# A change to a kernel

A Trainium2 kernel in raw Bass. Each change is traced through the code before it is run; then its result is given, and at the end why.

## The inputs

From the reference program:

~~~python
D_MODEL = 2048
BATCH = 1
SEQ = 256
DEPTH = 1
HEAD_DIM = 128
N_HEADS = D_MODEL // HEAD_DIM
N_FOX_HEADS = N_HEADS // 2
N_NSA_HEADS = N_HEADS - N_FOX_HEADS
NSA_GROUP = 4
NSA_KV_HEADS = N_NSA_HEADS // NSA_GROUP
D_MIX = (N_FOX_HEADS + N_NSA_HEADS) * HEAD_DIM
CMP_BLOCK = 32
CMP_STRIDE = 16
SLC_BLOCK = 64
SLC_TOPK = 16
WINDOW = 512
Q_BLOCK = 128
D_FF = -(-8 * D_MODEL // (3 * 256)) * 256
RMS_EPS = 1e-6
NEG_INF = -1e30
FORCE_SCORE = 1e9
FOX_W = N_FOX_HEADS * HEAD_DIM
NSA_W = N_NSA_HEADS * HEAD_DIM
KV_W = NSA_KV_HEADS * HEAD_DIM
IN_SPLITS = (FOX_W, FOX_W, FOX_W, N_FOX_HEADS, NSA_W, KV_W, KV_W, KV_W, KV_W, KV_W, KV_W, 3 * N_NSA_HEADS)
IN_WIDTH = sum(IN_SPLITS)
N_ATTN_HEADS = 8
ATTN_WIDTH = N_ATTN_HEADS * HEAD_DIM
N_CONV_GROUPS = 8
CONV_CH = N_CONV_GROUPS * HEAD_DIM
MIX_WIDTH = ATTN_WIDTH + CONV_CH
IN_COLS = 3 * ATTN_WIDTH + 2 * CONV_CH
CONV_K = 31
MOBA_BLOCK = 256
MOBA_TOPK = 3
Q_CHUNK = 128
N_MOD = 6
LN_EPS = 1e-5
NEG_INF_2 = -1e30
def setup_inputs(seed=0):
    out = dict(first_inputs(seed))
    for name, value in second_inputs(seed + 1).items():
        if name != "x":
            out[name + "_2"] = value
    return out
def setup_inputs(seed=0):
    import zlib
    import numpy as np
    out = dict(_drawn_inputs(seed))
    spreads = {}
    factors = {'attn_norm': 4.545,
     'fox_q_norm': 8.0,
     'fox_k_norm': 8.0,
     'nsa_q_norm': 8.0,
     'cmp_k_norm': 8.0,
     'slc_k_norm': 8.0,
     'win_k_norm': 8.0,
     'cmp_pos_k': 28.553,
     'cmp_pos_v': 7.786,
     'ffn_norm': 3.858,
     'mix_pre_g_2': 8.0,
     'mix_post_g_2': 181.127,
     'conv_b_2': 57.04,
     'conv_ln_g_2': 171.843,
     'conv_ln_b_2': 179.377,
     'ffn_pre_g_2': 182.105,
     'ffn_post_g_2': 200.0}
    for name, (base, spread) in spreads.items():
        noise = np.random.default_rng([zlib.crc32(name.encode()), seed]).standard_normal(out[name].shape)
        drawn = base * np.exp(spread * noise) if base else spread * noise
        out[name] = __import__('jax').numpy.asarray(drawn.astype(out[name].dtype))
    for name, factor in factors.items():
        out[name] = (out[name] * factor).astype(out[name].dtype)
    return out
~~~

## The kernel

This version passes the check below. Parts that the changes do not touch are left out, as marked.

~~~python
def build_two_blocks(nc, io, out):
    import concourse.bass as bass
    from concourse import mybir
    from contextlib import ExitStack
    F32, F32R = mybir.dt.float32, mybir.dt.float32r
    ACT = mybir.ActivationFunctionType
    ALU = mybir.AluOpType
    AX = mybir.AxisListType
    P = 128
    T, D = io["x"].shape[1], io["x"].shape[2]
    TT = T // P
    KD = D // P
    FF = io["w_gate"].shape[2]
    HD = io["fox_q_norm"].shape[1]
    FOX_H = io["fox_forget_bias"].shape[1]
    NSA_H, NSA_G = 8, 2
    HPG = NSA_H // NSA_G
    CW = 512
    HPC = CW // HD
    KPU = 2
    NU = KD // KPU
    RAW_SLOTS, SPLIT_SLOTS = 4, 4
    SCALE = HD ** -0.5
    CMP_STRIDE, CMP_BLOCK = 16, io["cmp_pos_k"].shape[1]
    N_CMP = T // CMP_STRIDE - 1
    CONV_K, CONV_CH = io["conv_w_2"].shape[1], io["conv_w_2"].shape[2]
    CONV_G = CONV_CH // P
# ... lines 28 to 33 left out
    def at(base, r, stride):
        return base if r is None else r * stride + base
    pos = {"C": 0, "U": 0, "R": 0, "A": 0}
    pending = []
    def chunk(w, n0, st, prev=None, k0=0, nu=NU, n_step=0, ada=None, **more):
# ... lines 39 to 50 left out
    o_qn = o_ff + FOX_H
    o_kv = o_qn + NSA_H * HD
# ... lines 53 to 61 stand in the diff
        S_IN1.append(chunk("w_in", n0, "act", prev))
# ... lines 63 to 71 stand in the diff
    def ada_pair(kind, col, dst, step=0, n=1):
        b = ada_blk[0]
        ada_blk[0] += n
        return [dict(kind=kind, col=col, dst=dst, blk=b, half=h, step=step) for h in range(2)]
# ... lines 76 to 84 left out
    S_OUT1, prev = out_pairs("w_out", "x", None,
# ... lines 86 to 88 left out
    def ffn(tag, dst, ada_list, f):
        steps, prev, pair0 = [], None, f * (FF // CW)
# ... lines 91 to 94 left out
        for g, n in enumerate(groups):
# ... lines 96 to 135 left out
            kc = 4 * n
# ... lines 137 to 155 left out
    IN2 = [(3 * 1024, ("keep_a", 0)), (4 * 1024, ("glu", 0)), (3 * 1024 + CW, ("keep_a", 1)),
           (4 * 1024 + CW, ("glu", 1)),
           (0, ("plain", "mq", 0)), (CW, ("plain", "mq", 4)), (2 * CW, ("plain", "mk", 0)),
           (3 * CW, ("plain", "mk", 4)), (4 * CW, ("value", "mv", 0)), (5 * CW, ("value", "mv", 4))]
    S_IN2 = []
    prev = None
# ... lines 162 to 168 stand in the diff
        cv = []
        if CONV_A <= i < CONV_B:
# ... lines 171 to 176 left out
        prev = cons
    LAST2 = prev
    S_OUT2, LAST_OUT2 = out_pairs("w_out_2", "y", None, [ada_pair("row", 2 * D + 3 * CW, 3 * CW), None], "mix2")
    S_FFN2, LAST_FFN2 = ffn("_2", "y", [("row2", 5 * D + q * CW, q * CW) for q in range(4)], 1)
    C_IN1, C_IN2 = len(S_IN1), S_IN2[0]["C"]
# ... lines 182 to 187 left out
    def note(steps, last):
        for s in steps:
            for trip in range(s.get("loop", 1)):
                for c in s.get("body", [s]):
                    p = c["prev"]
                    C = c["C"] + 2 * trip
# ... lines 194 to 203 left out
    for C in range(len(consumer_of)):
# ... lines 205 to 210 left out
    JOBS = []
    for h in range(FOX_H):
        JOBS.append(dict(q="fq", k="fk", v="fv", h=h, kv=h, o=h, chunk=h, first=True, last=True, gate=None,
                         table="mask", decay=True, cmp=False))
# ... lines 215 to 218 left out
    N_JOB1, N_OUT_1 = len(JOBS), FOX_H + NSA_H
    for h in range(8):
        JOBS.append(dict(q="mq", k="mk", v="mv", h=h, kv=h, o=N_OUT_1 + h, chunk=h, first=True, last=True,
                         gate=None, table="mask2", decay=False, cmp=False))
    top = ExitStack()
    with top:
        def sb(name, shape, dt=F32, scope=None, side=None):
            kw = {"side": side} if side else {}
            return (scope or top).enter_context(nc.sbuf_tensor(name, shape, dt, **kw))
# ... lines 228 to 238 left out
        ones = sb("ones", [P, P])
        consts = sb("consts", [P, 4])
        cols = sb("cols", [P, P])
# ... lines 242 to 247 left out
        c_act = sb("c_act", [P, KD])
# ... lines 249 to 251 left out
        rstd = sb("rstd", [P, 6, TT])
# ... lines 253 to 259 stand in the diff
        right.close()
        right = ExitStack()
        rows0 = sb("rows0", [P, P], F32, right, "right")
        rows1 = sb("rows1", [2 * CMP_BLOCK, P], F32, right, "right")
        conv_rows = sb("conv_rows", [CONV_K, CONV_CH], F32, right, "right")
# ... lines 265 to 267 left out
        blk_k = sb("blk_k", [P, CMP_BLOCK, 64], F32, right, "right")
        blk_v = sb("blk_v", [P, CMP_BLOCK, 64], F32, right, "right")
# ... lines 270 to 287 left out
        A = ExitStack()
# ... lines 289 to 291 left out
        vals = {n: sb(n, [P, TT, k, HD], F32, A) for n, k in (("fv", FOX_H), ("vs", NSA_G), ("vw", NSA_G))}
        ws = sb("ws", [P, KD, 2, N_SMALL], F32R, A)
        small = sb("small", [P, TT, N_SMALL], F32, A)
        forget_bias = sb("forget_bias", [P, FOX_H], F32, A)
# ... lines 296 to 316 left out
        B = ExitStack()
        gate_row1 = sb("gate_row1", [P, D], F32, B)
        ada_raw = sb("ada_raw", [P, 2, KPU, CW], F32, B)
        ada_acc = sb("ada_acc", [P, CW], F32, B)
# ... lines 321 to 327 left out
        convT = sb("convT", [P, CONV_G, T], F32, Cs)
# ... lines 329 to 339 left out
        bank = [top.enter_context(nc.psum_tensor(f"bank{i}", [P, CW], F32)) for i in range(8)]
        def acc(C):
            return [bank[2 * (C % 2)], bank[2 * (C % 2) + 1]]
        TURN = [bank[4], bank[5]]
        MISC = [bank[6], bank[7]]
# ... lines 345 to 347 left out
        params_loaded, small_loaded = sem("params_loaded"), sem("small_loaded")
        x_loaded = [sem(f"x_loaded{t}") for t in range(TT)]
        tables_made = sem("tables_made")
        cols_turned, cols_ready = sem("cols_turned"), sem("cols_ready")
        c_ready = sem("c_ready")
# ... lines 353 to 358 left out
        ws_split_hi, ws_split, small_mm, small_out = (sem("ws_split_hi"), sem("ws_split"), sem("small_mm"),
                                                      sem("small_out"))
# ... lines 361 to 366 left out
        ada_bias_loaded, ada_used, ada_summed, ada_out = (sem("ada_bias_loaded"), sem("ada_used"),
                                                          sem("ada_summed"), sem("ada_out"))
        gate_loaded = sem("gate_loaded")
        blk_zero, blk_ready, cmp_used = sem("blk_zero"), sem("blk_ready"), sem("cmp_used")
# ... lines 371 to 379 left out
        o_hi, o_lo = sem("o_hi"), sem("o_lo")
        uT_zero, conv_pool, conv_dve = sem("uT_zero"), sem("conv_pool"), sem("conv_dve")
        ln_sum, ln_d, ln_sq, ln_var, ln_std, ln_y, ln_silu, ln_hi, ln_lo = (
            sem("ln_sum"), sem("ln_d"), sem("ln_sq"), sem("ln_var"), sem("ln_std"), sem("ln_y"), sem("ln_silu"),
            sem("ln_hi"), sem("ln_lo"))
# ... lines 385 to 388 left out
        def wait_read(eng, C, r=None):
            key, value = READ[C]
            eng.wait_ge(READ_SEM[key], at(value, r, 2))
        ROWS0 = [(io["attn_norm"][0].rearrange("(k p) -> k p", p=P), 0, KD),
                 (io["ffn_norm"][0].rearrange("(k p) -> k p", p=P), 16, KD),
                 (io["mix_pre_g_2"][0].rearrange("(k p) -> k p", p=P), 32, KD),
                 (io["ffn_pre_g_2"][0].rearrange("(k p) -> k p", p=P), 48, KD),
                 (io["c_2"][0].rearrange("(k p) -> k p", p=P), 64, KD),
                 (io["fox_q_norm"], 80, 1), (io["fox_k_norm"], 81, 1), (io["nsa_q_norm"], 82, 1),
# ... lines 398 to 425 left out
        def run(steps, eng, do):
            for s in steps:
                if "loop" in s:
                    with eng.Fori(0, s["loop"]) as r:
                        for c in s["body"]:
                            do(c, r)
                else:
                    do(s, None)
        @block.sync
        def _(sp):
            for t in range(TT):
                sp.dma_start(x_res[:, t, :], io["x"][0, t * P:(t + 1) * P, :]).then_inc(x_loaded[t], 16)
# ... lines 438 to 443 stand in the diff
                    return
                if R_CMP <= R < R_CMP + N_CMPU:
                    sp.wait_ge(cmp_used, R - R_CMP + 1)
                else:
                    sp.wait_ge(lo_done, at((R if R < R_CMP else R - N_CMPU) + 1, r, stride))
            def ada_load(c, r, i):
                a = c["ada"]
                unit = a["A"] + i
                if unit >= 2:
                    sp.wait_ge(ada_used, at(2 * (unit - 1), r, 16))
                k = a["half"] * 8 + 2 * i
                n0 = at(a["col"], r, a["step"])
# ... lines 456 to 464 stand in the diff
                    slot_free(R, r, 2 * c["nu"])
                    k = c["k0"] + KPU * u
                    n0 = at(c["n0"], r, c["n_step"])
                    sp.dma_start(raw[:, R % RAW_SLOTS], W[c["w"]][:, k:k + KPU, bass.ds(n0, CW)]).then_inc(
                        raw_loaded[R % RAW_SLOTS], 16)
                    if c["ada"] and u in (1, 2, 5, 6)[:4]:
                        ada_load(c, r, (1, 2, 5, 6).index(u))
                if c["ada"] and c["nu"] < 7:
                    ada_load(c, r, 3)
            run(S_IN1, sp, load)
            for j in range(N_CMPU):
                R = R_CMP + j
                slot_free(R, None, 0)
                src = io["cmp_w_k" if j < 4 else "cmp_w_v"][0].rearrange("l d e -> d l e")
                l0 = 8 * (j % 4)
                sp.dma_start(raw[:, R % RAW_SLOTS].rearrange("p a n -> p (a n)").rearrange("p (l e) -> p l e", e=HD),
                             src[:, l0:l0 + 8, :]).then_inc(raw_loaded[R % RAW_SLOTS], 16)
            c0 = S_OUT1[0]
            for u in range(RAW_SLOTS):
                slot_free(c0["R"] + u, None, 0)
# ... lines 485 to 492 stand in the diff
                        R = c["R"] + u
                        if u >= RAW_SLOTS:
                            slot_free(R, r, 0)
# ... lines 496 to 503 stand in the diff
            run(S_FFN1, sp, load)
            run(S_IN2, sp, load)
            run(S_OUT2, sp, load)
            sp.wait_ge(o_lo, N_OUT_1 + 8)
            sp.wait_ge(ln_lo, 1)
            sp.dma_start(gate_row2[:, :], io["ffn_post_g_2"][0].partition_broadcast(P)).then_inc(gate_loaded, 16)
            run(S_FFN2, sp, load)
            for t in range(TT):
                for h in range(2):
                    sp.wait_ge(x_updated, 4 * (TT + t) + 2 * h + 2)
                    sp.dma_start(out[0, t * P:(t + 1) * P, h * D // 2:(h + 1) * D // 2],
                                 x_res[:, t, h * D // 2:(h + 1) * D // 2]).then_inc(out_stored, 16)
            sp.wait_ge(out_stored, 16 * 2 * TT)
        @block.gpsimd
        def _(pool):
            n = [0]
            def link(ins):
                n[0] += 1
                ins.then_inc(chain_p, 1)
                pool.wait_ge(chain_p, n[0])
# ... lines 524 to 546 left out
            for h in range(NSA_H):
                slope = 2.0 ** (-8.0 * (h + 1) / NSA_H)
# ... lines 549 to 554 stand in the diff
            pool.memset(vcmp[:, :, :], 0.0).then_inc(tables_made, 1)
            pool.wait_ge(parts_used, U_CMP)
            for blk in (blk_k, blk_v):
                pads = blk[:, :, :].rearrange("p l (g n) -> p l g n", g=NSA_G)[:, :, :, N_CMP:]
                pool.memset(pads, 0.0).then_inc(blk_zero, 1)
            pool.wait_ge(o_lo, N_OUT_1)
# ... lines 561 to 565 left out
            pool.wait_ge(turn_out_a, TURNS.index(("glu", 0)) + 1)
            pool.wait_ge(turn_out_d, TURNS.index(("glu", 0)) + 1)
            for k in range(CONV_K):
                for g in CONV_POOL:
                    t0 = CONV_CUT if g == CONV_POOL[-1] else 0
                    src = uT[:, g, k + t0:k + T]
# ... lines 572 to 583 left out
        def _(pe):
# ... lines 585 to 658 left out
            def gemm(c, r, before=lambda u: None, after=lambda u: None):
                hi, lo = (act_hi, act_lo) if c["st"] == "act" else (mid_hi, mid_lo)
                C, nu = c["C"], c["nu"]
                A_ = acc(C)
                for u in range(nu):
# ... lines 664 to 674 stand in the diff
                    U = c["U"] + u
                    pe.wait_ge(lo_done, at(U + 1, r, 2 * nu))
# ... lines 677 to 691 left out
                    if c is S_IN1[SMALL_OUT + 2] and u == 3:
                        pe.wait_ge(lf_d, 2)
                        pe.wait_ge(tables_made, 2)
                        o = MISC[0][0:FOX_H, 0:T]
                        pe.matmul(o, lf[:, 5, 0, :], upper[:, :], start=True, stop=False)
                        pe.matmul(MISC[0][0:FOX_H, P:T], lf[:, 5, 1, :], upper[:, 0:P], start=False,
                                  stop=True).then_inc(lf_cum, 1)
# ... lines 699 to 716 stand in the diff
                    b, s = JOBS[j], bank[j % 2]
# ... lines 718 to 738 left out
                def values(j):
# ... lines 740 to 748 left out
                    if b["cmp"]:
                        pe.wait_ge(cmp_pT_out, 1)
                        r0 = 32 * (b["h"] % 4)
# ... lines 752 to 765 left out
            wait_read(pe, C_IN1 - 2)
            wait_read(pe, C_IN1 - 1)
            pe.wait_ge(decay_ready, 1)
# ... lines 769 to 778 stand in the diff
                        w = raw[:, R % RAW_SLOTS].rearrange("p a n -> p (a n)")
                        for l in range(8):
                            ins = pe.matmul(MISC[kind][0:64, 0:HD], blk[:, 8 * j + l, :], w[:, l * HD:(l + 1) * HD],
                                            start=(j + l == 0), stop=(j == 3 and l == 7))
                        ins.then_inc(cmp_used, 1)
                if i == 3:
                    pe.wait_ge(kc_n, 1)
                    pe.transpose(MISC[0][:, T:T + 64], kcn[:, :], ident[0:64, 0:64]).then_inc(kc_turned, 1)
                if i == 4:
                    pe.wait_ge(kc_ready, 1)
                    pe.wait_ge(vc_ready, 1)
                    for h in range(NSA_H):
                        for t in range(TT):
                            g = h // HPG
                            c0 = (t * NSA_H + h) * 32
                            ins = pe.matmul(MISC[1][:, c0:c0 + 32], heads["nq"][:, h, t * P:(t + 1) * P],
                                            kcmpT[:, 32 * g:32 * g + 32], start=True, stop=True)
                    ins.then_inc(cmp_scored, 1)
                if i == 8:
                    pe.wait_ge(cmp_p, 1)
                    for hh in range(2):
                        for t in range(TT):
                            src = cmp_prob[:, t * NSA_H + hh * 4:t * NSA_H + hh * 4 + 4, :].rearrange(
                                "p h n -> p (h n)")
                            ins = pe.transpose(MISC[0][:, (hh * TT + t) * P:(hh * TT + t + 1) * P], src, ident[:, :])
                    ins.then_inc(cmp_pT, 1)
# ... lines 805 to 812 left out
            run(S_IN2[1:], pe, gemm)
            consume(LAST2, LAST_C["in2"], None)
            flush_acc(LAST_C["in2"])
# ... lines 816 to 829 stand in the diff
                                        stop=(g == CONV_G - 1))
                    ins.then_inc(ln_var, 1)
            attend(N_JOB1, len(JOBS), cost2, prob2, probT2, layer_norm)
# ... lines 833 to 836 left out
        def _(act):
            chain = [0]
            def link(ins):
# ... lines 840 to 852 stand in the diff
                n_sq[0] += 1
                act.wait_ge(ss_act, n_sq[0])
            def root(i):
                act.wait_ge(ms_ready, i + 1)
                act.activation(std[:, i, :], mean_sq[:, i, :], ACT.Sqrt, bias=consts[:, 0:1],
                               scale=1.0 / D).then_inc(std_ready, 1)
            def rows(i, i_stat):
# ... lines 860 to 863 left out
                act.activation(ysb[:, i % 2, 0:KPU * P], x_res[:, 0, j * KPU * P:(j + 1) * KPU * P], ACT.Copy,
                               scale=rstd[:, i_stat, 0:1]).then_inc(xn_ready_a, 1)
            def first_split(c, n, i_stat):
# ... lines 867 to 871 left out
                def before(u):
# ... lines 873 to 879 left out
            def pre(prev, C, r):
# ... lines 881 to 923 left out
                elif kind in ("normed", "kv"):
# ... lines 925 to 935 left out
                    act.activation(head_std[:, :], head_ss[:, :], ACT.Sqrt, bias=consts[:, 0:1],
                                   scale=1.0 / HD).then_inc(head_std_ready, 1)
            def post(prev, C, r):
                if prev is None or prev[0] in ("value", "keep_a", "add", "gate"):
                    return
                if prev[0] == "up":
                    q = prev[1]
                    k0 = at(prev[2], r, 4)
                    for t in range(TT):
                        act.wait_ge(h_turned, at(2 * q + t + 1, r, 2))
                        act.activation(mid_hi[:, bass.ds(k0, 4), t * P:(t + 1) * P],
                                       TURN[t][:, :].rearrange("p (k t) -> p k t", t=P), ACT.Copy).then_inc(
                            mid_hi_done, 1)
                    return
# ... lines 950 to 957 stand in the diff
                    if U >= SPLIT_SLOTS:
                        act.wait_ge(parts_used, at(U - SPLIT_SLOTS + 1, r, 2 * c["nu"]))
                    act.activation(w_hi[:, U % SPLIT_SLOTS].rearrange("p k n -> p (k n)"),
# ... lines 961 to 972 stand in the diff
                        for t, c0, n in ((0, 0, P), (1, P, T)):
# ... lines 974 to 976 left out
                            act.activation(prob[:, i % 2, c0:c0 + n], cost[:, i % 2, c0:c0 + n], ACT.Exp,
                                           bias=row_min[:, i % 2, t:t + 1], scale=-1.0,
# ... lines 979 to 991 left out
            act.wait_ge(tables_made, 1)
# ... lines 993 to 995 left out
                    square(0, t, q, x_res[:, t, q * CW:(q + 1) * CW])
# ... lines 997 to 1004 stand in the diff
            pre(LAST1, C_IN1, None)
            post(LAST1, C_IN1, None)
            def compressed(i):
                if i == 2:
                    act.wait_ge(cmp_used, 4)
                    link(act.activation(kcn[:, :], MISC[0][0:64, 0:HD], ACT.Square, accum_out=kc_ss[:, 0:1]))
                    act.activation(kc_ss[:, 1:2], kc_ss[:, 0:1], ACT.Sqrt, bias=consts[0:64, 0:1],
                                   scale=1.0 / HD).then_inc(kc_std, 1)
                if i == 6:
                    act.wait_ge(cmp_shift, 1)
                    act.activation(cmp_prob[:, :, :], cmp_cost[:, :, :], ACT.Exp, scale=-1.0).then_inc(cmp_exp, 1)
                if i == 9:
# ... lines 1017 to 1024 stand in the diff
            run(S_FFN1[1:], act, split)
            pre(LAST_FFN1, LAST_C["ffn1"], None)
            root(2)
            first_split(S_IN2[0], 2, 2)
            run(S_IN2[1:], act, split)
            act.wait_ge(parts_used, LAST_U["in2"])
# ... lines 1031 to 1051 stand in the diff
            for t in range(TT):
                for q in range(D // CW):
# ... lines 1054 to 1061 left out
        def _(dve):
            chain = [0]
            def link(ins):
                chain[0] += 1
                ins.then_inc(chain_d, 1)
                dve.wait_ge(chain_d, chain[0])
# ... lines 1068 to 1160 left out
            def post(prev, C, r):
                if prev is None or prev[0] in ("value", "keep_a", "add", "gate"):
                    return
                if prev[0] == "up":
                    q = prev[1]
                    k0 = at(prev[2], r, 4)
                    for t in range(TT):
                        dve.wait_ge(mid_hi_done, at(2 * q + t + 1, r, 2))
                        dve.tensor_tensor(mid_lo[:, bass.ds(k0, 4), t * P:(t + 1) * P],
                                          TURN[t][:, :].rearrange("p (k t) -> p k t", t=P),
                                          mid_hi[:, bass.ds(k0, 4), t * P:(t + 1) * P].bitcast(F32),
                                          ALU.subtract).then_inc(mid_lo_done, 1)
                    return
                dve.wait_ge(turned, TURNS.index(prev) + 1)
                keep(dve, prev, 1, lambda o, s, g: dve.tensor_scalar(o, s, g, None, ALU.mult), turn_out_d)
            conv_n, conv_at = [0], {}
            def conv_step(k, g):
# ... lines 1178 to 1184 left out
                src, wk, o = uT[:, g, k:k + n], conv_w_cols[:, g, k:k + 1], convT[:, g, 0:n]
# ... lines 1186 to 1191 left out
            def ada_step(c, r, i):
                a = c["ada"]
                unit = a["A"] + i
                dve.wait_ge(ada_loaded[unit % 2], at(16 * (unit // 2 + 1), r, 64))
                for kk in range(KPU):
                    k = a["half"] * 8 + 2 * i + kk
                    w = ada_raw[:, unit % 2, kk, :]
                    cc = c_act[:, k:k + 1]
# ... lines 1200 to 1206 stand in the diff
                    ins.then_inc(ada_used, 1)
            def ada_keep(a, r):
                dve.wait_ge(ada_summed, at(a["blk"] + 1, r, 1))
                if a["kind"] == "col":
                    j0 = a["dst"]
                    dve.tensor_copy(mod_cols[:, bass.ds(at(j0, r, 4), 4)], MISC[0][:, 0:4]).then_inc(ada_out, 1)
                else:
# ... lines 1214 to 1223 stand in the diff
                    if U >= SPLIT_SLOTS:
                        dve.wait_ge(parts_used, at(U - SPLIT_SLOTS + 1, r, 2 * nu))
                    dve.tensor_tensor(w_lo[:, U % SPLIT_SLOTS].rearrange("p k n -> p (k n)"),
                                      raw[:, R % RAW_SLOTS].rearrange("p k n -> p (k n)"),
                                      w_hi[:, U % SPLIT_SLOTS].bitcast(F32).rearrange("p k n -> p (k n)"),
                                      ALU.subtract).then_inc(lo_done, 1)
                    after(u)
                    for _ in range(-(-len(conv) // (nu - u))):
# ... lines 1232 to 1239 stand in the diff
                        dve.wait_ge(small_mm, 1)
# ... lines 1241 to 1249 stand in the diff
                        dve.scalar_tensor_tensor(lf[:, 1], lf[:, 0], -1.0, lf[:, 0], ALU.mult, ALU.max).then_inc(lf_d, 1)
                        link(dve.tensor_scalar(lf[:, 4], lf[:, 0], 0.0, None, ALU.min))
                    if c is S_IN1[SMALL_OUT + 2] and u == 1:
# ... lines 1253 to 1255 left out
                        link(dve.tensor_scalar(gate_e[:, :, :], gate_e[:, :, :], 1.0, None, ALU.add))
                        dve.reciprocal(gates[:, :, :], gate_e[:, :, :]).then_inc(gates_ready, 1)
                        dve.tensor_scalar(minus_eye[:, :], ident[0:FOX_H, 0:FOX_H], -1.0, None, ALU.mult)
# ... lines 1259 to 1267 stand in the diff
                        b = JOBS[i]
# ... lines 1269 to 1302 left out
            dve.tensor_copy(cols[:, 0:110], MISC[0][:, 0:110]).then_inc(cols_ready, 1)
            dve.tensor_copy(pos_cols[:, :], MISC[0][:, 128:192])
            dve.tensor_copy(conv_w_cols[:, :, 0:CONV_K],
                            MISC[1][:, 0:32 * CONV_G].rearrange("p (g k) -> p g k", k=32)[:, :, 0:CONV_K]).then_inc(
                cols_ready, 1)
            dve.wait_ge(cols_ready, 2)
# ... lines 1309 to 1311 left out
            dve.wait_ge(tables_made, 1)
            mean_root(0)
            dve.wait_ge(ws_split_hi, 1)
            dve.tensor_tensor(ws[:, :, 1, :], w_small[:, :, :], ws[:, :, 0, :].bitcast(F32), ALU.subtract).then_inc(
# ... lines 1316 to 1328 stand in the diff
                                "p (n l) -> p l n", l=CMP_STRIDE)
                            pc = pos_cols[:, kind * CMP_BLOCK + 16 * j:kind * CMP_BLOCK + 16 * j + 16]
# ... lines 1331 to 1336 stand in the diff
                    dve.tensor_scalar(kcn[:, :], MISC[0][0:64, 0:HD], kc_ss[:, 2:3], None, ALU.mult).then_inc(kc_n, 1)
                if i == 3:
                    dve.wait_ge(cmp_used, 8)
                    dve.wait_ge(tables_made, 2)
# ... lines 1341 to 1345 left out
                    dve.tensor_scalar(kcmpT[:, :], MISC[0][:, T:T + 64], cols[:, 83:84], None, ALU.mult).then_inc(
# ... lines 1347 to 1355 left out
                if i == 7:
# ... lines 1357 to 1363 left out
                    link(dve.tensor_tensor(cmp_min[:, :].rearrange("p (t h) -> p t h", t=TT),
                                           cmp_min[:, :].rearrange("p (t h) -> p t h", t=TT),
                                           gates[:, :, :].rearrange("p t (h b) -> p t h b", b=3)[:, :, :, 0], ALU.mult))
# ... lines 1367 to 1376 stand in the diff
                if kept:
# ... lines 1378 to 1393 left out
            run(S_IN2[1:], dve, split)
            dve.wait_ge(parts_used, LAST_U["in2"])
# ... lines 1396 to 1408 stand in the diff
                                      conv_rs[:, :].unsqueeze(1).to_broadcast([P, CONV_G, T]),
                                      ALU.mult).then_inc(ln_y, 1)
                if i == N_JOB1 + 10:
                    dve.wait_ge(ln_hi, 1)
                    dve.tensor_tensor(mid_lo[:, CONV_G:, :], convT[:, :, :], mid_hi[:, CONV_G:, :].bitcast(F32),
# ... lines 1414 to 1420 stand in the diff
            mean_root(4)
            dve.wait_ge(gate_loaded, 32)
# ... lines 1423 to 1433 left out
def kernel(**inputs):
# ... lines 1435 to 1439 left out
    arrays, io = {}, {}
    for name in INPUTS:
        a = np.ascontiguousarray(inputs[name])
        arrays[f"in_{name}"] = a
        io[name] = nc.dram_tensor(f"in_{name}", a.shape, mybir.dt.from_np(a.dtype), kind="ExternalInput").ap()
# ... lines 1445 to 1449 left out
~~~

## The check

Each version is built for the chip and then run in the instruction-level simulator with its race detector on. The run must end, and the outputs must be finite and agree with the reference within bounds. A version can fail by a data race, a semaphore race, a deadlock, NaN or inf, wrong values, a read of memory that it has not written, or a refusal by the build. The simulator fills memory that was never written with NaN and refuses most reads of bytes that still belong to an earlier tile.

## Change 1, to the kernel above

~~~diff
--- before.py
+++ after.py
@@ -53,9 +53,10 @@
     o_gt = o_kv + 6 * NSA_G * HD
     N_SMALL = FOX_H + 3 * NSA_H
     IN1 = [(0, ("normed", "fq", 0)), (CW, ("normed", "fq", 4)), (2 * CW, ("normed", "fk", 0)),
-           (3 * CW, ("normed", "fk", 4)), (4 * CW, ("value", "fv", 0)), (5 * CW, ("value", "fv", 4)),
+           (3 * CW, ("normed", "fk", 4)), (4 * CW, ("value", "fv", 0)),
            (o_qn, ("normed", "nq", 0)), (o_qn + CW, ("normed", "nq", 4)), (o_kv, ("plain", "kcvc", 0)),
-           (o_kv + CW, ("kv", "ks", 0)), (o_kv + 2 * CW, ("kv", "kw", 0))]
+           (o_kv + CW, ("kv", "ks", 0)), (o_kv + 2 * CW, ("kv", "kw", 0)),
+           (5 * CW, ("value", "fv", 4))]
     S_IN1 = []
     prev = None
     for n0, cons in IN1:
@@ -63,9 +64,10 @@
         prev = cons
     LAST1 = prev
     SMALL_OUT = 5
-    assert IN1[SMALL_OUT - 1][1][0] == IN1[SMALL_OUT][1][0] == "value"
+    assert IN1[SMALL_OUT - 1][1][0] == "value"
     R_CMP = pos["R"]
     N_CMPU = 2 * 4
+    EARLY = 3
     pos["R"] += N_CMPU
     U_CMP = pos["U"]
     ada_blk = [0]
@@ -162,7 +164,7 @@
     CONV_POOL = [1, 2, 3]
     CONV_DVE = [g for g in range(CONV_G) if g not in CONV_POOL]
     CONV_A, CONV_B = 3, 5
-    CONV_CUT = 64
+    CONV_CUT = 128
     early = [(k, g) for k in range(CONV_K) for g in CONV_DVE + CONV_POOL[-1:] if g < 4]
     late = [(k, g) for k in range(CONV_K) for g in CONV_DVE if g >= 4]
     for i, (n0, cons) in enumerate(IN2):
@@ -253,7 +255,7 @@
         head_ss = sb("head_ss", [P, TT * HPC])
         head_std = sb("head_std", [P, TT * HPC])
         head_rstd = sb("head_rstd", [P, TT * HPC])
-        ada_bias = sb("ada_bias", [1, CW])
+        ada_bias = sb("ada_bias", [P, CW])
         right = ExitStack()
         act_hi = sb("act_hi", [P, KD, T], F32R, right, "right")
         act_lo = sb("act_lo", [P, KD, T], F32R, right, "right")
@@ -438,6 +440,13 @@
             sp.dma_start(w_small[:, :, 0:FOX_H], W["w_in"][:, :, o_ff:o_ff + FOX_H]).then_inc(small_loaded, 16)
             sp.dma_start(w_small[:, :, FOX_H:N_SMALL], W["w_in"][:, :, o_gt:o_gt + 3 * NSA_H]).then_inc(
                 small_loaded, 16)
+            for src, r0, k in ROWS0:
+                sp.dma_start(rows0[r0:r0 + k, :], src).then_inc(params_loaded, 16)
+            sp.dma_start(rows1[0:CMP_BLOCK, :], io["cmp_pos_k"][0]).then_inc(params_loaded, 16)
+            sp.dma_start(rows1[CMP_BLOCK:, :], io["cmp_pos_v"][0]).then_inc(params_loaded, 16)
+            sp.dma_start(conv_rows[:, :], io["conv_w_2"][0]).then_inc(params_loaded, 16)
+            sp.dma_start(forget_bias[:, :], io["fox_forget_bias"][0].partition_broadcast(P)).then_inc(
+                params_loaded, 16)
             def slot_free(R, r, stride):
                 R -= RAW_SLOTS
                 if R < 0:
@@ -456,9 +465,9 @@
                 sp.dma_start(ada_raw[:, unit % 2], W["ada_w_2"][:, k:k + KPU, bass.ds(n0, CW)]).then_inc(
                     ada_loaded[unit % 2], 16)
                 if a["half"] == 0 and i == 0:
-                    if a["blk"] >= 1:
-                        sp.wait_ge(ada_summed, at(a["blk"], r, 1))
-                    sp.dma_start(ada_bias[:, :], io["ada_b_2"][0:1, bass.ds(n0, CW)]).then_inc(ada_bias_loaded, 16)
+                    if unit < 2:
+                        sp.wait_ge(tables_made, 2)
+                    sp.dma_start(ada_bias[0:1, :], io["ada_b_2"][0:1, bass.ds(n0, CW)]).then_inc(ada_bias_loaded, 16)
             def load(c, r):
                 for u in range(c["nu"]):
                     R = c["R"] + u
@@ -485,8 +494,6 @@
                 sp.dma_start(raw[:, (c0["R"] + u) % RAW_SLOTS],
                              W["w_out"][:, KPU * u:KPU * u + KPU, 0:CW]).then_inc(
                     raw_loaded[(c0["R"] + u) % RAW_SLOTS], 16)
-            sp.wait_ge(o_lo, N_OUT_1)
-            sp.dma_start(gate_row1[:, :], io["mix_post_g_2"][0].partition_broadcast(P)).then_inc(gate_loaded, 16)
             def load_out1(c, r):
                 if c is c0:
                     for u in range(c["nu"]):
@@ -496,8 +503,12 @@
                             sp.dma_start(raw[:, R % RAW_SLOTS],
                                          W["w_out"][:, KPU * u:KPU * u + KPU, 0:CW]).then_inc(
                                 raw_loaded[R % RAW_SLOTS], 16)
+                        if u == 0:
+                            sp.wait_ge(o_lo, N_OUT_1)
                         if u in (1, 2, 5, 6):
                             ada_load(c, r, (1, 2, 5, 6).index(u))
+                    sp.dma_start(gate_row1[:, :], io["mix_post_g_2"][0].partition_broadcast(P)).then_inc(
+                        gate_loaded, 16)
                 else:
                     load(c, r)
             run(S_OUT1, sp, load_out1)
@@ -549,6 +560,7 @@
                 link(pool.tensor_scalar(cmp_tab[:, :, h, :], cmp_tab[:, :, h, :], slope, None, ALU.mult))
             link(pool.affine_select(out=cmp_tab[:, :, :, :], in_=cmp_tab[:, :, :, :], pattern=pat,
                                     compare_op=ALU.is_ge, fill=BIG, base=base, channel_multiplier=1))
+            pool.memset(ada_bias[:, :], 0.0)
             link(pool.memset(cmp_ok[:, :, :], 1.0))
             link(pool.affine_select(out=cmp_ok[:, :, :], in_=cmp_ok[:, :, :], pattern=[pat[0], pat[2]],
                                     compare_op=ALU.is_ge, fill=0.0, base=base, channel_multiplier=1))
@@ -664,11 +676,12 @@
                     if u == 0:
                         if C >= 2:
                             wait_read(pe, C - 2, r)
-                        if c.get("first") == "mix1":
-                            pe.wait_ge(o_lo, N_OUT_1)
-                        if c.get("first") == "mix2":
-                            pe.wait_ge(o_lo, N_OUT_1 + 8)
-                            pe.wait_ge(ln_lo, 1)
+                    if c.get("first") == "mix1":
+                        pe.wait_ge(o_lo, KPU * (u + 1))
+                    if c.get("first") == "mix2" and u < NU - CONV_G // KPU:
+                        pe.wait_ge(o_lo, N_OUT_1 + KPU * (u + 1))
+                    if c.get("first") == "mix2" and u == NU - CONV_G // KPU:
+                        pe.wait_ge(ln_lo, 1)
                     if c.get("first") == "ffn":
                         pe.wait_ge(mid_lo_done, 2 * (c["pairs"] - (0 if u >= nu - 2 else 1)))
                     before(u)
@@ -699,18 +712,14 @@
                     a = c["ada"]
                     if a and a["half"] == 1 and u == 5:
                         pe.wait_ge(ada_used, at(2 * (a["A"] + 4), r, 16))
-                        pe.wait_ge(ada_bias_loaded, at(16 * (a["blk"] + 1), r, 16))
                         if a["blk"] >= 1:
                             pe.wait_ge(ada_out, at(a["blk"], r, 1))
                         if a["kind"] == "col":
                             for j in range(4):
-                                pe.matmul(MISC[0][:, j:j + 1], ada_acc[:, j * P:(j + 1) * P], ones[:, 0:1],
-                                          start=True, stop=False)
-                                ins = pe.matmul(MISC[0][:, j:j + 1], ada_bias[0:1, j * P:(j + 1) * P],
-                                                ones[0:1, 0:1], start=False, stop=True)
+                                ins = pe.matmul(MISC[0][:, j:j + 1], ada_acc[:, j * P:(j + 1) * P], ones[:, 0:1],
+                                                start=True, stop=True)
                         else:
-                            pe.matmul(MISC[0][:, :], ones[:, :], ada_acc[:, :], start=True, stop=False)
-                            ins = pe.matmul(MISC[0][:, :], ones[0:1, :], ada_bias[0:1, :], start=False, stop=True)
+                            ins = pe.matmul(MISC[0][:, :], ones[:, :], ada_acc[:, :], start=True, stop=True)
                         ins.then_inc(ada_summed, 1)
             def attend(j0, j1, cost, prob, probT, hook=lambda i: None):
                 def scores(j):
@@ -769,10 +778,10 @@
             pe.wait_ge(turn_out_a, len(IN1) - 2)
             pe.wait_ge(turn_out_d, len(IN1) - 2)
             def compressed(i):
-                if i in (1, 2):
-                    kind, blk = i - 1, (blk_k, blk_v)[i - 1]
-                    pe.wait_ge(blk_zero, i)
-                    pe.wait_ge(blk_ready, i)
+                if i in (0, 1):
+                    kind, blk = i, (blk_k, blk_v)[i]
+                    pe.wait_ge(blk_zero, i + 1)
+                    pe.wait_ge(blk_ready, i + 1)
                     for j in range(4):
                         R = R_CMP + 4 * kind + j
                         pe.wait_ge(raw_loaded[R % RAW_SLOTS], 16 * (R // RAW_SLOTS + 1))
@@ -816,14 +825,14 @@
             pe.wait_ge(turn_out_a, len(TURNS))
             pe.wait_ge(turn_out_d, len(TURNS))
             def layer_norm(i):
-                if i == N_JOB1 + 3:
+                if i == N_JOB1 + 2:
                     pe.wait_ge(conv_pool, 1)
                     pe.wait_ge(conv_dve, len(early) + len(late))
                     for g in range(CONV_G):
                         ins = pe.matmul(MISC[0][:, 0:T], ones[:, :], convT[:, g, :], start=(g == 0),
                                         stop=(g == CONV_G - 1))
                     ins.then_inc(ln_sum, 1)
-                if i == N_JOB1 + 6:
+                if i == N_JOB1 + 5:
                     pe.wait_ge(ln_sq, 1)
                     for g in range(CONV_G):
                         ins = pe.matmul(MISC[1][:, 0:T], ones[:, :], conv_sq[:, g, :], start=(g == 0),
@@ -840,13 +849,6 @@
                 chain[0] += 1
                 ins.then_inc(chain_a, 1)
                 act.wait_ge(chain_a, chain[0])
-            for src, r0, k in ROWS0:
-                act.dma_start(rows0[r0:r0 + k, :], src).then_inc(params_loaded, 16)
-            act.dma_start(rows1[0:CMP_BLOCK, :], io["cmp_pos_k"][0]).then_inc(params_loaded, 16)
-            act.dma_start(rows1[CMP_BLOCK:, :], io["cmp_pos_v"][0]).then_inc(params_loaded, 16)
-            act.dma_start(conv_rows[:, :], io["conv_w_2"][0]).then_inc(params_loaded, 16)
-            act.dma_start(forget_bias[:, :], io["fox_forget_bias"][0].partition_broadcast(P)).then_inc(
-                params_loaded, 16)
             n_sq = [0]
             def square(i, t, q, src):
                 act.activation(ysb[:, 0, :], src, ACT.Square, accum_out=sq_sum[:, i, t, q:q + 1]).then_inc(ss_act, 1)
@@ -950,8 +952,8 @@
                 i = TURNS.index(prev)
                 act.wait_ge(turned, i + 1)
                 keep(act, prev, 0, lambda o, s, g: act.activation(o, s, ACT.Copy, scale=g), turn_out_a)
-            def split(c, r, before=lambda u: None):
-                for u in range(c["nu"]):
+            def split(c, r, before=lambda u: None, units=None):
+                for u in units or range(c["nu"]):
                     before(u)
                     R, U = c["R"] + u, c["U"] + u
                     act.wait_ge(raw_loaded[R % RAW_SLOTS], at(16 * (R // RAW_SLOTS + 1), r, 16 * 2 * c["nu"] // 4))
@@ -961,12 +963,19 @@
                                    raw[:, R % RAW_SLOTS].rearrange("p k n -> p (k n)"), ACT.Copy).then_inc(hi_done, 1)
                     if u == 3:
                         pre(c["prev"], c["C"], r)
+                    if c is S_IN1[SMALL_OUT] and u == 6:
+                        act.wait_ge(cols_ready, 2)
+                        act.activation(c_act[:, :], cols[:, 64:64 + KD], ACT.Silu).then_inc(c_ready, 1)
                     if c is S_IN1[SMALL_OUT + 1] and u == 6:
                         act.wait_ge(lf_d, 1)
                         link(act.activation(lf[:, 2], lf[:, 1], ACT.Exp, scale=-1.0))
                         act.activation(lf[:, 3], lf[:, 2], ACT.Ln, bias=consts[:, 2:3]).then_inc(lf_a, 1)
                         act.activation(gate_e[:, :, :], small[:, :, FOX_H:], ACT.Exp, scale=-1.0).then_inc(gate_exp, 1)
-                post(c["prev"], c["C"], r)
+                if u == c["nu"] - 1:
+                    post(c["prev"], c["C"], r)
+            def early_split(c, i, j1):
+                if j1 - 1 <= i < j1 - 1 + EARLY:
+                    split(c, None, units=[i - (j1 - 1)])
             def attend(j0, j1, cost, prob, probT, row_min, row_sum, hook=lambda i: None):
                 for i in range(j0, j1 + 3):
                     if i < j1:
@@ -997,8 +1006,6 @@
             root(0)
             act.wait_ge(small_loaded, 32)
             act.activation(ws[:, :, 0, :], w_small[:, :, :], ACT.Copy).then_inc(ws_split_hi, 1)
-            act.wait_ge(cols_ready, 2)
-            act.activation(c_act[:, :], cols[:, 64:64 + KD], ACT.Silu).then_inc(c_ready, 1)
             first_split(S_IN1[0], 0, 0)
             run(S_IN1[1:], act, split)
             act.wait_ge(parts_used, LAST_U["in1"])
@@ -1017,8 +1024,10 @@
                     act.wait_ge(cmp_pT, 1)
                     act.activation(cmp_probT[:, :, :].rearrange("p h t -> p (h t)"), MISC[0][:, :],
                                    ACT.Copy).then_inc(cmp_pT_out, 1)
+                early_split(S_OUT1[0], i, N_JOB1)
             attend(0, N_JOB1, cost1, prob1, probT1, row_min1, row_sum1, compressed)
-            run(S_OUT1, act, split)
+            split(S_OUT1[0], None, units=range(EARLY, NU))
+            run(S_OUT1[1:], act, split)
             pre(LAST_OUT1, LAST_C["out1"], None)
             root(1)
             first_split(S_FFN1[0], 1, 1)
@@ -1031,21 +1040,25 @@
             pre(LAST2, LAST_C["in2"], None)
             post(LAST2, LAST_C["in2"], None)
             def layer_norm(i):
-                if i == N_JOB1 + 5:
+                if i == N_JOB1 + 4:
                     act.wait_ge(ln_d, 1)
                     act.activation(conv_sq[:, :, :], convT[:, :, :], ACT.Square).then_inc(ln_sq, 1)
-                if i == N_JOB1 + 7:
+                if i == N_JOB1 + 6:
                     act.wait_ge(ln_var, 1)
                     act.activation(conv_rs[:, :], MISC[1][:, 0:T], ACT.Sqrt, bias=consts[:, 1:2],
                                    scale=1.0 / CONV_CH).then_inc(ln_std, 1)
-                if i == N_JOB1 + 9:
+                early_split(S_OUT2[0], i, len(JOBS))
+                if i == N_JOB1 + 8:
                     act.wait_ge(ln_y, 1)
                     for g in range(CONV_G):
-                        link(act.activation(convT[:, g, :], convT[:, g, :], ACT.Silu, bias=cols[:, 102 + g:103 + g],
-                                            scale=cols[:, 94 + g:95 + g]))
+                        act.activation(convT[:, g, :], convT[:, g, :], ACT.Silu, bias=cols[:, 102 + g:103 + g],
+                                       scale=cols[:, 94 + g:95 + g]).then_inc(ln_silu, 1)
+                if i == N_JOB1 + 10:
+                    act.wait_ge(ln_silu, CONV_G)
                     act.activation(mid_hi[:, CONV_G:, :], convT[:, :, :], ACT.Copy).then_inc(ln_hi, 1)
             attend(N_JOB1, len(JOBS), cost2, prob2, probT2, row_min2, row_sum2, layer_norm)
-            run(S_OUT2, act, split)
+            split(S_OUT2[0], None, units=range(EARLY, NU))
+            run(S_OUT2[1:], act, split)
             act.wait_ge(parts_used, LAST_U["out2"])
             pre(LAST_OUT2, LAST_C["out2"], None)
             root(3)
@@ -1200,7 +1213,8 @@
                     if k == 0:
                         if a["blk"] >= 1:
                             dve.wait_ge(ada_summed, at(a["blk"], r, 1))
-                        ins = dve.tensor_scalar(ada_acc[:, :], w, cc, None, ALU.mult)
+                        dve.wait_ge(ada_bias_loaded, at(16 * (a["blk"] + 1), r, 16))
+                        ins = dve.scalar_tensor_tensor(ada_acc[:, :], w, cc, ada_bias[:, :], ALU.mult, ALU.add)
                     else:
                         dve.wait_ge(ada_used, at(2 * unit + kk, r, 16))
                         ins = dve.scalar_tensor_tensor(ada_acc[:, :], w, cc, ada_acc[:, :], ALU.mult, ALU.add)
@@ -1214,10 +1228,10 @@
                     row = gate_row1 if a["kind"] == "row" else gate_row2
                     o = row[:, bass.ds(at(a["dst"], r, CW), CW)]
                     dve.tensor_tensor(o, MISC[0][:, :], o, ALU.mult).then_inc(ada_out, 1)
-            def split(c, r, before=lambda u: None, after=lambda u: None):
+            def split(c, r, before=lambda u: None, after=lambda u: None, units=None):
                 nu = c["nu"]
                 conv = list(c.get("conv", []))
-                for u in range(nu):
+                for u in units or range(nu):
                     before(u)
                     R, U = c["R"] + u, c["U"] + u
                     dve.wait_ge(hi_done, at(U + 1, r, 2 * nu))
@@ -1232,8 +1246,14 @@
                         conv_step(*conv.pop(0))
                     if c["ada"] and u in (1, 2, 5, 6):
                         ada_step(c, r, (1, 2, 5, 6).index(u))
+                    if u == 2 and c is S_OUT1[2]:
+                        dve.wait_ge(gate_loaded, 16)
                     if u == 2 and c["keep"]:
                         ada_keep(c["keep"], r)
+                    if c is S_IN1[SMALL_OUT + 1] and u == 3:
+                        dve.wait_ge(small_mm, 2)
+                        dve.tensor_copy(small[:, :, :].rearrange("p t n -> p (t n)"),
+                                        MISC[0][:, 0:TT * N_SMALL]).then_inc(small_out, 1)
                     if u == 3:
                         pre(c["prev"], c["C"], r)
                     if c is S_IN1[SMALL_OUT] and u == 3:
@@ -1241,9 +1261,6 @@
                         dve.tensor_copy(ysb[0:2 * N_SMALL, 0, 0:T], MISC[0][0:2 * N_SMALL, 0:T]).then_inc(
                             small_folded, 1)
                     if c is S_IN1[SMALL_OUT + 1] and u == 3:
-                        dve.wait_ge(small_mm, 2)
-                        dve.tensor_copy(small[:, :, :].rearrange("p t n -> p (t n)"),
-                                        MISC[0][:, 0:TT * N_SMALL]).then_inc(small_out, 1)
                         dve.wait_ge(small_out, 1)
                         link(dve.tensor_tensor(lf[:, 0], small[:, :, 0:FOX_H],
                                                forget_bias[:, :].unsqueeze(1).to_broadcast([P, TT, FOX_H]), ALU.add))
@@ -1259,9 +1276,14 @@
                     if c is S_IN1[SMALL_OUT + 2] and u == 6:
                         dve.wait_ge(lf_cum, 1)
                         dve.tensor_copy(decay[:, :], MISC[0][0:FOX_H, 0:T]).then_inc(decay_ready, 1)
+                if u < nu - 1:
+                    return
                 if c["ada"] and nu < 7:
                     ada_step(c, r, 3)
                 post(c["prev"], c["C"], r)
+            def early_split(c, i, j1):
+                if j1 - 1 <= i < j1 - 1 + EARLY:
+                    split(c, None, units=[i - (j1 - 1)])
             def attend(j0, j1, cost, prob, row_min, row_sum, row_inv, hook=lambda i: None):
                 for i in range(j0, j1 + 3):
                     if i < j1:
@@ -1316,13 +1338,11 @@
                 ws_split, 1)
             first_split(S_IN1[0], 0, 0)
             run(S_IN1[1:], dve, split)
-            pre(LAST1, C_IN1, None)
-            post(LAST1, C_IN1, None)
             dve.wait_ge(parts_used, U_CMP)
             dve.wait_ge(gates_ready, 1)
             def compressed(i):
-                if i in (0, 1):
-                    kind, blk, src = ((0, blk_k, "kc"), (1, blk_v, "vc"))[i]
+                if i in (-1, 0):
+                    kind, blk, src = ((0, blk_k, "kc"), (1, blk_v, "vc"))[i + 1]
                     for g in range(NSA_G):
                         for j in range(2):
                             tok = heads[src][:, g, CMP_STRIDE * j:CMP_STRIDE * (j + N_CMP)].rearrange(
@@ -1331,6 +1351,7 @@
                             ins = dve.tensor_tensor(blk[:, 16 * j:16 * j + 16, 32 * g:32 * g + N_CMP], tok,
                                                     pc.unsqueeze(2).to_broadcast([P, 16, N_CMP]), ALU.add)
                     ins.then_inc(blk_ready, 1)
+                early_split(S_OUT1[0], i, N_JOB1)
                 if i == 2:
                     dve.wait_ge(kc_std, 1)
                     link(dve.reciprocal(kc_ss[:, 2:3], kc_ss[:, 1:2]))
@@ -1367,10 +1388,11 @@
                     dve.tensor_tensor(cmp_prob[:, :, :], cmp_prob[:, :, :],
                                       cmp_min[:, :].unsqueeze(2).to_broadcast([P, TT * NSA_H, 32]),
                                       ALU.mult).then_inc(cmp_p, 1)
+            compressed(-1)
             attend(0, N_JOB1, cost1, prob1, row_min1, row_sum1, row_inv1, compressed)
-            dve.wait_ge(gate_loaded, 16)
             dve.wait_ge(c_ready, 1)
-            run(S_OUT1, dve, split)
+            split(S_OUT1[0], None, units=range(EARLY, NU))
+            run(S_OUT1[1:], dve, split)
             def last_add(prev, C, U, kept=None):
                 dve.wait_ge(parts_used, U)
                 pre(prev, C, None)
@@ -1396,13 +1418,14 @@
             pre(LAST2, LAST_C["in2"], None)
             post(LAST2, LAST_C["in2"], None)
             def layer_norm(i):
-                if i == N_JOB1 + 4:
+                if i == N_JOB1 + 3:
                     dve.wait_ge(ln_sum, 1)
                     link(dve.tensor_scalar(conv_mu[:, :], MISC[0][:, 0:T], 1.0 / CONV_CH, None, ALU.mult))
                     dve.tensor_tensor(convT[:, :, :], convT[:, :, :],
                                       conv_mu[:, :].unsqueeze(1).to_broadcast([P, CONV_G, T]),
                                       ALU.subtract).then_inc(ln_d, 1)
-                if i == N_JOB1 + 8:
+                early_split(S_OUT2[0], i, len(JOBS))
+                if i == N_JOB1 + 7:
                     dve.wait_ge(ln_std, 1)
                     link(dve.reciprocal(conv_rs[:, :], conv_rs[:, :]))
                     dve.tensor_tensor(convT[:, :, :], convT[:, :, :],
@@ -1414,7 +1437,8 @@
                                       ALU.subtract).then_inc(ln_lo, 1)
                     dve.wait_ge(ln_lo, 1)
             attend(N_JOB1, len(JOBS), cost2, prob2, row_min2, row_sum2, row_inv2, layer_norm)
-            run(S_OUT2, dve, split)
+            split(S_OUT2[0], None, units=range(EARLY, NU))
+            run(S_OUT2[1:], dve, split)
             last_add(LAST_OUT2, LAST_C["out2"], LAST_U["out2"])
             mean_root(3)
             gated_add(3, 0)
~~~

### Trace

1. Hunks, in order.
- IN1: ("value","fv",4) moves from index 5 to last. Index 5 is now nq 0, and LAST1 is that value chunk.
- SMALL_OUT assertion weakened; EARLY = 3 added.
- CONV_CUT goes from 64 to 128.
- ada_bias grows from [1, CW] to [P, CW].
- SP takes over the parameter DMAs (rows0, rows1, conv_rows, forget_bias; params_loaded).
- The ada_bias load loses its ada_summed wait and gains a tables_made wait for the first unit.
- load_out1: the o_lo wait moves behind u == 0; the gate_row1 load follows the first chunk.
- Pool: memset of ada_bias.
- PE: o_lo waits become per unit; the bias matmuls go; blk matmuls and layer-norm steps move one iteration earlier.
- ACT: parameter DMAs out; c_act moved; split takes units; early_split added; SiLU chain changed.
- DVE: bias added in the first ada step; small copy moved before pre; split takes units; early_split added; pre/post of LAST1 removed; compressed(-1) added; gate_loaded wait moved.

2. ada_bias. The allocator reserves 2 KiB on every partition for either shape, so space does not change. Pool zeroes all 128 rows and SP then writes row 0. The first load waits `sp.wait_ge(tables_made, 2)`. The printed vcmp memset raises tables_made and stands later in Pool's queue. A Q7 core does its share of each instruction in order, so completion on all cores covers the earlier memset. The other increments are left out. The sum over partitions by `ones` adds row 0 once and 127 zero rows, so the value is right.

3. Can a later bias DMA overwrite row 0 before DVE reads it? With eight units per block, block 1 starts at unit 8 and waits ada_used >= 2 * 7 = 14, so units 0 to 6 are finished. DVE reads the bias only in the k == 0 instruction of unit 0. The removed PE wait went with the removed PE read. DVE waits `ada_bias_loaded` at 16 for block 0 and 32 for block 1. This closes. The operands (SBUF tensor, [P,1] scalar, SBUF tensor) are an ordinary VectorE form, all starting at partition 0.

4. ACT loses `act.wait_ge(cols_ready, 2)` ahead of first_split. Is the gain column still written first? DVE copies cols, waits cols_ready 2, and only then runs mean_root(0). ACT's `root(0)` waits `ms_ready` 1 before first_split. If mean_root raises ms_ready, as its pairing with root indicates, cols is covered. The act_hi space reused as rows0 is covered by the same chain, since the cols copies follow the PE transposes that read the rows.

5. c_act is now written in S_IN1[5] at u == 6, while DVE's `c_ready` wait stays after attend. early_split reaches ada_step, which reads c_act, before that wait. DVE has by then waited hi_done for later ACT splits. The Trainium skill's PSUM page calls the ScalarE queue strict FIFO, so a later ACT instruction's completion covers the SiLU. This suspicion closes on that order.

6. Index 5 is now a normed chunk. DVE waits `small_mm` 2 and copies small before `pre`, so its own reuse of ysb follows the PE read. What ACT's normed branch writes, and where PE issues the second small matmul, are in lines left out; no finding rests on them. DVE's removed pre and post concern a value chunk. post returns at once for "value", and DVE's pre for that kind is not printed.

7. compressed(-1) on DVE reads kc and compressed(0) reads vc, both from index 7 in IN1. Their post runs at the end of chunk 8, and DVE afterwards waits hi_done through chunk 10. The blk buffers wait `parts_used, U_CMP`. PE at i = 0 waits blk_ready 1 and blk_zero 1, and at i = 1 waits 2 of each. Both are supplied without a later DVE step. Closed.

8. The early split, on ACT and DVE, with j1 = N_JOB1: `if j1 - 1 <= i < j1 - 1 + EARLY` gives u = 0 at i = j1-1, u = 1 at i = j1, u = 2 at i = j1+1. Raw slots: SP loads c0's units 0 to 3 before load_out1, each behind slot_free, so ACT's raw_loaded wait and DVE's hi_done wait can be met. Does split do more than split weights? On DVE, `if c["ada"] and u in (1, 2, 5, 6)` calls ada_step. For c0, ada is not None, because load_out1 calls `ada_load(c, r, ...)` for it unconditionally and that indexes `a["A"]`.

9. So at i = j1 DVE executes, for unit 0, `dve.wait_ge(ada_loaded[unit % 2], at(16 * (unit // 2 + 1), r, 64))`, which is ada_loaded[0] >= 16. Who raises it? SP, in load_out1: at u == 0 it runs `sp.wait_ge(o_lo, N_OUT_1)`, and only at u == 1 does it reach ada_load index 0. The load therefore needs o_lo = N_OUT_1, which is 16 with 8 + 8 outputs: every output of the first attention, the last included.

10. When does o_lo reach 16? The incrementing line is left out. The names pair ACT's hi with DVE's lo throughout (hi_done/lo_done, mid_hi_done/mid_lo_done, ln_hi/ln_lo), so the low half is DVE's subtraction. The printed loops are `for i in range(j0, j1 + 3)` with the scores and exp of job i under `if i < j1`. The extra trips j1, j1+1, j1+2 exist to drain job j1-1 through later stages with a lag of up to 3. Its scores are made at i = j1-1; transposition, values and output follow. An output at lag 2 or 3 falls at i = j1+1 or j1+2, behind the DVE wait at i = j1.

11. The circle: DVE at i = j1 waits ada_loaded[0]; SP waits o_lo 16; o_lo 16 comes from DVE's own queue, later. VectorE runs its queue in order, so nothing passes the wait. The circle would open only if the last o_lo came at lag 1 or less before the hook, which the three drain trips speak against. Previously all DVE ada steps followed attend, so the same SP wait was harmless.

12. Remaining places. S_OUT2's early units use the ordinary `load`, whose ada_load waits only on ada_used, so that site has no such circle. The gate_row1 load follows c0 and DVE waits gate_loaded before the keep of S_OUT1[2]; SP reaches it once c0's units drain. PE's per-unit o_lo waits count 2, 4, ... 16 over eight units, matching two heads per unit. For mix2, units 0 to 3 wait 18 to 24 and unit 4 waits ln_lo. CONV_CUT 128 makes Pool start at t0 = 128, and the DVE count, taken from the early and late lists, does not change. The SiLU writes are disjoint slices, and the copy waits ln_silu 8.

13. Ranking: the wait circle of steps 9 to 11 is the only fault found. It would hold on every schedule and come at the end of the first attention. Its one unseen premise is the trip of the last o_lo, and the loop bounds point to a trip after the wait. The ysb question of step 6 stays open but is only possible. The forecast is a deadlock, with DVE, SP and then the other engines waiting for ever.

Verdict before the run: it deadlocks (chance of passing: 17 in 100).

### Result

The version deadlocked.

~~~text
DeadlockException: Deadlock detected!
simulate(): machine quiescent with 30 timeline(s) still parked — deadlock:
  core 0 I-13159: parked on SemWait { wait: SyncWait { sync_type: semaphore, id: 100, ant_name: Some("raw_loaded0"), wait_mode: sem_ge_imm, wait_value: Some(416), wait_reg: None }, receive_overhead_ns: 4 }
  core 0 I-16391: parked on SemWait { wait: SyncWait { sync_type: semaphore, id: 145, ant_name: Some("ada_loaded0"), wait_mode: sem_ge_imm, wait_value: Some(16), wait_reg: None }, receive_overhead_ns: 11 }
  core 0 I-2370: parked on SemWait { wait: SyncWait { sync_type: semaphore, id: 180, ant_name: Some("o_lo"), wait_mode: sem_ge_imm, wait_value: Some(16), wait_reg: None }, receive_overhead_ns: 35 }
  core 0 I-271: parked on SemWait { wait: SyncWait { sync_type: semaphore, id: 180, ant_name: Some("o_lo"), wait_mode: sem_ge_imm, wait_value: Some(16), wait_reg: None }, receive_overhead_ns: 0 }
  core 0 I-4565: parked on SemWait { wait: SyncWait { sync_type: semaphore, id: 105, ant_name: Some("lo_done"), wait_mode: sem_ge_imm, wait_value: Some(91), wait_reg: None }, receive_overhead_ns: 29 }
[cut]
~~~

## Trying a fix

Steps 8 to 11 found this fault. `ada_loaded0` at 16 is the DVE wait in early unit 1; the two waits on `o_lo` at 16 fit SP and Pool. `lo_done` 91 is PE at unit 2. A repair must run those ada steps after attention, leaving SP's guard.

~~~diff
--- before.py
+++ after.py
@@ -1245,5 +1245,5 @@
                     for _ in range(-(-len(conv) // (nu - u))):
                         conv_step(*conv.pop(0))
-                    if c["ada"] and u in (1, 2, 5, 6):
+                    if c["ada"] and u in (1, 2, 5, 6) and (c is not S_OUT1[0] or u >= EARLY):
                         ada_step(c, r, (1, 2, 5, 6).index(u))
                     if u == 2 and c is S_OUT1[2]:
@@ -1392,4 +1392,6 @@
             attend(0, N_JOB1, cost1, prob1, row_min1, row_sum1, row_inv1, compressed)
             dve.wait_ge(c_ready, 1)
+            for i in range(EARLY - 1):
+                ada_step(S_OUT1[0], None, i)
             split(S_OUT1[0], None, units=range(EARLY, NU))
             run(S_OUT1[1:], dve, split)
~~~

The last outputs no longer stand behind an ada wait, so `o_lo` can reach 16 and SP can load both ada slots. Steps 0 and 1 then run in order before steps 2 and 3, with the same `ada_used` counts and after `c_ready`. The early weight splits stay. The risk is a hidden fault: PE starts the output product before all `o_lo` increments, and the banks of the attention outputs are not printed. The second early split is also untried. Chance of passing: 77 in 100.

The patched version passed the check.

The run confirms that the ada steps of `S_OUT1[0]` can follow `attend`; it was not run on a chip. The patch cures the fault. Both early splits and SP's guard stay. DVE's unit 3 comes behind ada steps 0 and 1, as it did in change 1; what moved is that the early units 1 and 2 no longer carry those steps. "Must run those ada steps after attention" is too strict: they need only follow DVE's last `o_lo` increment, whose line is left out. The check found no other fault in the patched version.

## Why change 1 failed

The rule comes from the code: a wait must not precede, on its own queue, the work its signal needs. Before change 1 the whole of S_OUT1 came after `attend` on DVE, so its ada steps stood behind every output that SP's wait counts. A chip would hang too (not run); the Trainium skill's debugging page names unsatisfiable waits as a cause of hangs.

The trace in hindsight. The forecast was right. Step 9 found the pair of waits; steps 10 and 11 closed the circle.

Step 12 is false in "CONV_CUT 128 makes Pool start at t0 = 128": the code has `t0 = CONV_CUT if g == CONV_POOL[-1] else 0`, so this holds for group 3 alone, and groups 1 and 2 start at 0.

Step 10 inferred the o_lo increment and the trip of the last output from names and loop bounds; the two results together bear out that the last o_lo falls behind DVE's wait. Step 13 is false in "Its one unseen premise": that DVE raises o_lo was unseen as well, since step 10 took it from the names. Steps 4 and 6 leaned on left-out lines. The ysb doubt of step 6 also stands in the patched version, which the check accepted; that settles nothing about the chip.

To carry over. When units of a later stage are pulled into an earlier loop on one engine, list every wait those units carry, side steps such as `ada_step` included, and check that no signal they need depends on work still behind them on that engine.
